# A change to a kernel

A Trainium2 kernel in raw Bass. Each change is traced through the code before it is run; then its result is given, and at the end why.

## The inputs

From the reference program:

~~~python
D_MODEL = 1024
BATCH = 1
SEQ = 256
DEPTH = 2
MEM_LEN = 256
HEAD_DIM = 64
EPS = 1e-6
A_WIDTH = D_MODEL // 2
A_HEADS = A_WIDTH // HEAD_DIM
MOBA_BLOCK = 256
MOBA_TOPK = 3
MOBA_QCHUNK = 64
B_HEADS = 4
B_VW = D_MODEL // 4
B_DV = B_VW // B_HEADS
B_DK = B_DV // 2
B_KW = B_HEADS * B_DK
GATE_RANK = 16
GATE_TEMP = 16.0
GLA_CHUNK = 64
M_WIDTH = D_MODEL // 4
M_HEADS = 4
M_DH = M_WIDTH // M_HEADS
IN_SPLITS = (A_WIDTH, A_WIDTH, A_WIDTH, A_WIDTH,
             B_KW, B_KW, B_VW, B_VW, GATE_RANK,
             M_WIDTH, M_WIDTH)
IN_PROJ = sum(IN_SPLITS)
CHUNK = 64
N_MIXERS = 2
D_FF = 256 * ((8 * D_MODEL // 3 + 255) // 256)
RMS_EPS = 1e-6
L2_EPS = 1e-6
SC_WIDTH = 3
GDN_HEAD_DIM = 128
GDN_K_HEADS = D_MODEL // 128
GDN_V_HEADS = 2 * GDN_K_HEADS
GDN_KEY_DIM = GDN_K_HEADS * GDN_HEAD_DIM
GDN_VAL_DIM = GDN_V_HEADS * GDN_HEAD_DIM
GDN_CONV_WIDTH = 4
GDN_CONV_DIM = 2 * GDN_KEY_DIM + GDN_VAL_DIM
GDN_IN_DIM = GDN_CONV_DIM + GDN_VAL_DIM + 2 * GDN_V_HEADS
def setup_inputs(seed=0):
    out = dict(first_inputs(seed))
    for name, value in second_inputs(seed + 1).items():
        if name != "x":
            out[name + "_2"] = value
    return out
def setup_inputs(seed=0):
    import zlib
    import numpy as np
    out = dict(_drawn_inputs(seed))
    spreads = {}
    factors = {'g_q_moba': 8.0,
     'g_k_moba': 8.0,
     'b_gate_up': 2.892,
     'g_gla_out': 5.729,
     'g_mem': 8.0,
     'g_q_mem': 8.0,
     'g_k_mem': 8.0,
     'gdn_dt_bias_2': 64.0,
     'gdn_norm_w_2': 35.909,
     'gdn_a_log_2': 8.0}
    for name, (base, spread) in spreads.items():
        noise = np.random.default_rng([zlib.crc32(name.encode()), seed]).standard_normal(out[name].shape)
        drawn = base * np.exp(spread * noise) if base else spread * noise
        out[name] = __import__('jax').numpy.asarray(drawn.astype(out[name].dtype))
    for name, factor in factors.items():
        out[name] = (out[name] * factor).astype(out[name].dtype)
    return out
~~~

## The kernel

This version passes the check below. Parts that the changes do not touch are left out, as marked.

~~~python
import math
import numpy as np
import concourse.bass as bass
from concourse import mybir
from contextlib import ExitStack
F32 = mybir.dt.float32
F32R = mybir.dt.float32r
BF16 = mybir.dt.bfloat16
U8 = mybir.dt.uint8
ACT = mybir.ActivationFunctionType
ALU = mybir.AluOpType
AX = mybir.AxisListType
P = 128
T = 256
TT = T // P
D = 1024
KT = D // P
EPS = 1e-6
RING = 4
SLOT = 2048
LEAD = 2
class Chain:
    def __init__(self, eng, sem):
        self.eng, self.sem, self.n = eng, sem, 0
    def mark(self, ins):
        self.n += 1
        ins.then_inc(self.sem, 1)
# ... lines 28 to 34 left out
        self.sem, self.base = sem, base
# ... lines 36 to 41 left out
        self.w_hi = self.sb("w_hi", [P, RING, SLOT], F32R)
# ... lines 43 to 46 left out
        self.w_lo = self.sb("w_lo", [P, RING, SLOT], F32R)
        self.x = self.sb("x", [P, TT, D])
        self.x_hi = self.sb("x_hi", [P, KT, T], F32R)
        self.x_lo = self.sb("x_lo", [P, KT, T], F32R)
        self.ident = self.sb("ident", [P, P])
# ... lines 52 to 65 left out
        self.A = [self.ps(f"A{i}") for i in range(4)]
        self.G = [self.ps(f"G{i}") for i in range(2)]
        self.M = [self.ps(f"M{i}") for i in range(2)]
        self.raw_full = [self.sem(f"raw_full{i}") for i in range(RING)]
        self.w_hi_ready = self.sem("w_hi_ready")
        self.w_lo_ready = self.sem("w_lo_ready")
        self.unit_used = self.sem("unit_used")
# ... lines 73 to 82 left out
        self.sizes = []
    def columns(self, ap, width=P, side=0):
# ... lines 85 to 90 left out
    def vectors(self, name, l, width=P):
# ... lines 92 to 96 left out
    def sb(self, name, shape, dt=F32):
        t = self.ctx.enter_context(self.nc.sbuf_tensor(self.prefix + name, shape, dt))
        size = {BF16: 2, U8: 1}.get(dt, 4) * math.prod(shape[1:])
        if size % 64:
            self.ctx.enter_context(self.nc.sbuf_tensor(self.prefix + name + "_end", [P, 64 - size % 64], U8))
        return t
# ... lines 103 to 109 left out
        sem, base = self.shared[name]
# ... lines 111 to 114 left out
class Walk:
    def __init__(self, net, eng, chain_sem=None):
        self.net, self.eng, self.u = net, eng, 0
        self.chain = Chain(eng, chain_sem) if chain_sem is not None else None
    def load(self, dst_dims, src):
        u, net = self.u, self.net
        if u >= RING:
            self.eng.wait_ge(net.unit_used, u - RING + 1)
        k, m = dst_dims[0], dst_dims[-1]
        for piece in range(2):
            if len(dst_dims) == 2:
                assert k % 2 == 0
                dst = net.raw[:, u % RING, piece * k * m // 2:(piece + 1) * k * m // 2]
                dst = dst.rearrange("p (k n) -> p k n", k=k // 2)
                part = src[:, piece * k // 2:(piece + 1) * k // 2, :]
            else:
                dst = net.raw[:, u % RING, 0:k * 2 * m].rearrange("p (k g n) -> p k g n", k=k, g=2)[:, :, piece, :]
                part = src[:, :, piece, :]
            self.eng.dma_start(dst, part).then_inc(net.raw_full[u % RING], 16)
        self.u += 1
    def split_hi(self, half=None):
        net, v, act = self.net, self.u, self.eng
# ... lines 137 to 141 left out
        act.wait_ge(net.raw_full[v % RING], 32 * (v // RING + 1))
        if v >= RING:
            act.wait_ge(net.unit_used, v - RING + 1)
        ins = act.activation(net.w_hi[:, v % RING, part], net.raw[:, v % RING, part], ACT.Copy)
        if half != 0:
            ins.then_inc(net.w_hi_ready, 1)
    def split_lo(self, half=None):
        net, v, dve = self.net, self.u, self.eng
# ... lines 150 to 155 left out
        ins = dve.tensor_tensor(net.w_lo[:, v % RING, part], net.raw[:, v % RING, part],
                                net.w_hi[:, v % RING, part].bitcast(F32), ALU.subtract)
        if half != 0:
            ins.then_inc(net.w_lo_ready, 1)
    def piece(self, u, x_hi, x_lo, k0, nk, width, pieces, tt, c, ks, out, start, stop):
        net, pe = self.net, self.eng
        n = nk * pieces * width
        assert net.sizes[u] == n, (u, net.sizes[u], n)
        hi = net.w_hi[:, u % RING, 0:n].rearrange("p (k c n) -> p k c n", k=nk, c=pieces)
        lo = net.w_lo[:, u % RING, 0:n].rearrange("p (k c n) -> p k c n", k=nk, c=pieces)
# ... lines 166 to 172 left out
    def unit(self, x_hi, x_lo, k0, nk, width, banks, start, stop, pieces=1, quarter=None, ahead=0):
        net, u, pe = self.net, self.u + ahead, self.eng
        if not quarter:
            pe.wait_ge(net.w_lo_ready, u + 1)
        for tt in range(TT) if quarter is None else [quarter // 2]:
            for c in range(pieces):
                ks = range(nk) if quarter is None else range(quarter % 2 * nk // 2, (quarter % 2 + 1) * nk // 2)
# ... lines 180 to 185 stand in the diff
        net, pe = self.net, self.eng
        for tt in range(TT):
            for h in range(2):
                pe.wait_ge(*pre.lo(pre.groups.index((tt, h)) + 1))
                for q in range(2):
                    if pre.joined and (tt, h, q) in ((0, 1, 0), (0, 1, 1)):
                        pre.turn(pe, 2 + q)
                    self.unit(net.x_hi, net.x_lo, 4 * h, 4, 512, banks, h == 0, h == 1, quarter=2 * tt + q,
                              ahead=h if tt == 0 else 0)
    def last_units(self, post, parts):
        net, pe = self.net, self.eng
        u = self.u
        for tt in range(TT):
            for n, (x_hi, x_lo, k0, ready) in enumerate(parts):
                if tt == 0:
                    pe.wait_ge(net.w_lo_ready, u + n + 1)
                    if ready is not None:
                        pe.wait_ge(*ready)
                for c in range(2):
# ... lines 205 to 208 left out
                    if n == len(parts) - 1 and tt == 1 and post.then is not None:
                        if c == 1:
                            mm.then_inc(net.unit_used, 1)
                        post.then.turn(pe, c)
                if tt == 1 and (n < len(parts) - 1 or post.then is None):
                    mm.then_inc(net.unit_used, 1)
        self.u += len(parts)
class Pre:
    def __init__(self, net, name, g, before, x=None, x_hi=None, x_lo=None):
        self.net, self.g = net, g
# ... lines 219 to 226 left out
        self.hi = net.shared_sem("pre_x_hi", 4)
        self.lo = net.shared_sem("pre_x_lo", 4)
        self.r_ready = net.shared_sem("pre_r", 1)
        self.x = net.x if x is None else x
        self.x_hi = net.x_hi if x_hi is None else x_hi
        self.x_lo = net.x_lo if x_lo is None else x_lo
        self.banks = [net.G[0], net.G[1], net.M[0], net.M[1]]
    def part(self, m, n):
        tt, h = self.groups[n]
        return m[:, 4 * h:4 * h + 4, tt * P:(tt + 1) * P]
    def turn(self, pe, n):
        tt, h = self.groups[n]
# ... lines 239 to 258 left out
        tt, h = self.groups[n]
# ... lines 260 to 283 left out
        act, net = w.eng, self.net
        for tt in range(TT):
# ... lines 286 to 295 left out
        self.net, self.g_row, self.scale, self.brow_free = net, g_row, scale, brow_free
# ... lines 297 to 299 left out
        self.r_ready = net.shared_sem("post_r", 2)
# ... lines 301 to 307 left out
        act, net = w.eng, self.net
# ... lines 309 to 315 left out
        act, net = w.eng, self.net
# ... lines 317 to 338 left out
        dve, net = w.eng, self.net
# ... lines 340 to 362 left out
class Ffn:
    def __init__(self, net, name, w_gu, w_dn, pre_g, post_row, before, brow_free):
        self.net, self.w_gu, self.w_dn = net, w_gu, w_dn
# ... lines 366 to 394 left out
        for unit in self.order:
# ... lines 396 to 402 left out
    def banks(self, j):
# ... lines 404 to 409 left out
        net = self.net
# ... lines 411 to 414 left out
    def turn(self, w, j):
        net, pe = self.net, w.eng
        pe.wait_ge(*self.hidden(j + 1))
        bank = self.turn_bank(j)
# ... lines 419 to 424 left out
        net = self.net
# ... lines 426 to 428 left out
        net, pe = self.net, w.eng
# ... lines 430 to 482 left out
        net, dve = self.net, w.eng
        dve.wait_ge(net.unit_used, self.unit_end["g", j, 1])
        for tt in range(TT):
# ... lines 486 to 490 left out
        for tt in range(TT):
# ... lines 492 to 518 left out
HD = 64
HEADS_A, HEADS_M, HEADS_B = 8, 4, 4
DK_B = 32
RANK = 16
LEVELS = [64, 32, 16, 8, 4, 2, 1]
CLAMP = -43.0
CHUNKS = {"b": (2048, 512), "gb": (2560, 256), "rb": (2816, 16), "m": (2832, 512), "qa": (0, 512), "ka": (512, 512),
          "va": (1024, 512), "ga": (1536, 512)}
class Block:
    def __init__(self, net, name, l, dram, gain, before):
        self.net, self.l, self.x_before, self.name = net, l, (before[0] if l else None), name
# ... lines 530 to 535 left out
        self.before = before
# ... lines 537 to 577 left out
        self.evacs = [x[1] for x in self.steps if x[0] == "evac"]
# ... lines 579 to 585 left out
        self.evacuated = s("evacuated", 2 * len(self.evacs))
# ... lines 587 to 589 left out
        self.misc_done = s("misc_done", len(self.misc))
        self.misc_free = s("misc_free", len(self.misc))
# ... lines 592 to 606 left out
        self.u0 = len(net.sizes)
        for x in self.steps:
            if x[0] == "unit" and x[3] == "0":
                net.sizes.append(KT * CHUNKS[x[1]][1] if x[1] in ("gb", "rb") else 4 * 512)
            elif x[0] == "out" and x[3] == "0":
                net.sizes.append(4 * 512)
# ... lines 613 to 619 stand in the diff
        self.cat = net.sb("cat", [P, TT, D])
# ... lines 621 to 626 stand in the diff
        self.zb, self.soft_t = net.sb("zb", [P, T]), net.sb("soft_t", [P, T])
        self.decay = net.sb("decay", [P, T])
# ... lines 629 to 651 left out
        self.xpre = Pre(net, n, self.x_g, self.before)
        self.catT_hi = [net.x_hi, net.x_hi, self.mem_hi, self.mem_hi]
        self.catT_lo = [net.x_lo, net.x_lo, self.mem_lo, self.mem_lo]
    def misc_no(self, step):
        return self.misc.index(step)
# ... lines 657 to 660 left out
    def pool(self, pool):
        net = self.net
        if self.x_before is not None:
            pool.wait_ge(*self.prev.misc_done(len(self.misc)))
# ... lines 665 to 669 left out
    def sp(self, w):
        def cols(m, rows, at, width):
            return m[rows[0]:rows[1], at:at + width].rearrange("(k p) n -> p k n", p=P)
        for step in self.steps:
# ... lines 674 to 680 left out
            elif step[1] in ("gb", "rb"):
                at, width = CHUNKS[step[1]]
# ... lines 683 to 685 left out
    def pe(self, w):
        net, pe = self.net, w.eng
        ident = net.ident
        def take_misc(step):
# ... lines 690 to 692 left out
            elif n >= 2:
                pe.wait_ge(*self.misc_free(n - 1))
# ... lines 695 to 706 left out
        for step in self.steps:
# ... lines 708 to 713 left out
            elif kind == "xpre":
                pe.wait_ge(*self.mempre.gained(4))
                self.xpre.pe(pe)
            elif kind == "unit":
# ... lines 718 to 724 stand in the diff
                banks = [[net.A[i % 3]], [net.A[(i + 1) % 3]]]
# ... lines 726 to 734 stand in the diff
            elif kind == "turn":
                y = step[1]
                bank = take_misc(step)
                if y == "qkb":
# ... lines 739 to 746 stand in the diff
                    first = 2 * int(y[2]) if len(y) == 3 else 0
                    parts = [src[:, :, (first + q) * P:(first + q + 1) * P] for q in range(2)]
                for q, part in enumerate(parts):
                    rows = part.shape[2]
                    for tt in range(TT):
                        mm = pe.transpose(bank[0:rows, q * T + tt * P:q * T + (tt + 1) * P],
                                          part[:, tt, :], ident[:, :])
                mm.then_inc(self.misc_done.sem, 1)
            elif kind == "z":
                bank = take_misc(step)
                pe.wait_ge(*self.misc_free(self.misc_no(("turn", "rb")) + 1))
                pe.wait_ge(*self.small_loaded(32))
                pe.matmul(bank[:, 0:T], self.w_gate[:, :], self.rbT[:, :], start=True, stop=True)\
                  .then_inc(self.misc_done.sem, 1)
            elif kind == "level":
# ... lines 762 to 779 left out
                else:
                    for t in range(TT):
                        tok = slice(t * P, (t + 1) * P)
# ... lines 783 to 798 left out
            elif kind == "score":
                n = int(step[1])
                bank = take_g(step)
                if n < HEADS_A:
                    pe.wait_ge(*self.misc_free(self.misc_no(("turn", "qa1")) + 1))
                    pe.wait_ge(*self.misc_free(self.misc_no(("turn", "ka1")) + 1))
# ... lines 805 to 826 left out
            elif kind == "pv":
                n = int(step[1])
                i = self.item_no(n)
                pe.wait_ge(*self.misc_free(self.misc_no(("pturn", step[1])) + 1))
# ... lines 831 to 836 left out
                if n < HEADS_A:
                    pe.wait_ge(*self.evacuated(2 * self.evacs.index("va") + 2))
# ... lines 839 to 849 left out
            elif kind == "cturn":
# ... lines 851 to 858 left out
                mm.then_inc(self.misc_done.sem, 1)
            elif kind == "out":
                c, h, q = (int(x) for x in step[1:4])
                if h == 1:
                    pe.wait_ge(*self.cat_lo(2))
                    if q == 0:
                        pe.wait_ge(*self.evacuated(2 * len(self.evacs)))
# ... lines 866 to 873 left out
    def act(self, w):
        net, act = self.net, w.eng
        for step in self.steps:
# ... lines 877 to 881 left out
            elif kind == "rms":
                self.mempre.act_r(w, self.r_mem)
                self.xpre.act_r(w)
            elif kind == "hi":
                w.split_hi(int(step[1]))
            elif kind == "evac":
                c = step[1]
                i = 2 * self.evacs.index(c)
# ... lines 890 to 897 stand in the diff
                    act.activation(self.y[c][:, tt, :], net.A[(i + tt) % 3][:, 0:width], ACT.Copy,
                                   scale=r[:, tt:tt + 1]).then_inc(self.evacuated.sem, 1)
            elif kind == "norm1":
# ... lines 901 to 903 left out
                w.chain(act.activation(self.ssh[:, i, 0:n], self.ssh[:, i, 0:n], ACT.Ln,
                                       scale=1.0 / HD, bias=EPS))
# ... lines 906 to 911 stand in the diff
                if kind == "cturn":
                    g = int(step[1])
                    act.activation(self.catT_hi[g][:, 2 * g:2 * g + 2, :], bank[:, :], ACT.Copy)\
                       .then_inc(self.misc_free.sem, 1)
                    continue
                if kind == "pturn":
                    n = int(step[1])
                    width = (3 if n < HEADS_A else 4) * P
                    ins = act.activation(self.PT[:, self.item_no(n) % 2, 0:width], bank[:, 0:width], ACT.Copy)
                elif kind == "z":
                    ins = act.activation(self.zb[:, :], bank[:, 0:T], ACT.Identity, bias=self.b_gate)
# ... lines 923 to 930 stand in the diff
                    first = 2 * int(y[2]) if len(y) == 3 else 0
                    ins = act.activation(dst[:, first:first + 2, :], bank[:, :], ACT.Copy,
                                         scale=self.head_g[y[0:2]])
                ins.then_inc(self.misc_free.sem, 1)
            elif kind == "decay":
                act.wait_ge(*self.misc_free(self.misc_no(("z",)) + 1))
# ... lines 937 to 944 left out
            elif kind == "gate1":
# ... lines 946 to 949 left out
                if step[1] != "a":
                    w.chain.sync()
                    w.chain(act.activation(g, g, ACT.Ln, bias=1.0))
                    act.activation(g, g, ACT.Exp, scale=-1.0).then_inc(self.sigm.sem, 1)
            elif kind in ("gate_ln", "gate_exp"):
# ... lines 955 to 958 left out
                else:
                    act.activation(g, g, ACT.Exp, scale=-1.0).then_inc(self.sigm.sem, 1)
# ... lines 961 to 978 left out
        for step in self.steps:
# ... lines 980 to 983 left out
    def dve(self, w):
        net, dve = self.net, w.eng
        w.chain.mark(dve.memset(self.ones[:, :], 1.0))
        w.chain(dve.memset(self.att[:, :, :, :], 0.0))
        for step in self.steps:
# ... lines 989 to 995 left out
            elif kind == "norm1":
# ... lines 997 to 1000 left out
                if y != "gla":
                    c = {"mk": "mem", "qm": "m"}.get(y, y)
                    dve.wait_ge(*self.evacuated(2 * self.evacs.index(c) + 2))
# ... lines 1004 to 1010 left out
            elif kind == "norm2":
# ... lines 1012 to 1015 left out
                for tt in range(TT):
                    s = src[:, tt, :].rearrange("p (h d) -> p h d", d=HD)
                    r = self.ssh[:, i, tt * heads:(tt + 1) * heads].unsqueeze(2).to_broadcast([P, heads, HD])
                    ins = dve.tensor_tensor(s, s, r, ALU.mult)
# ... lines 1020 to 1025 stand in the diff
                w.chain(dve.scalar_tensor_tensor(out=self.soft_t[:, :], in0=self.zb[:, :], scalar=0.0,
                                                 in1=self.soft_t[:, :], op0=ALU.min, op1=ALU.subtract))
                w.chain(dve.tensor_tensor_scan(self.decay[:, :], self.ones[:, :], self.soft_t[:, :], 0.0,
                                               ALU.mult, ALU.add))
# ... lines 1030 to 1037 left out
            elif kind == "spread":
                dve.wait_ge(*self.b_exp(1))
                dve.wait_ge(*self.misc_free(self.misc_no(("turn", "qkb")) + 1))
# ... lines 1041 to 1046 left out
            elif kind == "gate1":
                y, g = self.gate_src[step[1]]
                c = {"b": "gb", "m": "m", "a": "ga"}[step[1]]
                dve.wait_ge(*self.evacuated(2 * self.evacs.index(c) + 2))
# ... lines 1051 to 1151 left out
class Conv:
    def __init__(self, net, name, dram, gain, before, brow_free):
        self.net = net
# ... lines 1155 to 1161 left out
        self.width = taps.shape[0]
# ... lines 1163 to 1191 left out
    def banks(self, n):
        A = self.net.A
        return (A[0], A[1]) if n % 2 == 0 else (A[2], A[3])
    def pe(self, w):
        net, pe = self.net, w.eng
        if not self.pre.joined:
            self.pre.pe(pe)
        for step in self.steps:
# ... lines 1200 to 1213 left out
            elif kind in ("turncv", "turnb"):
                half = int(step[1])
                src, banks, sem, ready = (self.cvs, net.G, self.cv_turned, self.cv) if kind == "turncv" \
# ... lines 1217 to 1236 left out
    def act(self, w):
        net, act = self.net, w.eng
        if not self.pre.joined:
            self.pre.act(w)
        for step in self.steps:
# ... lines 1242 to 1259 left out
            elif kind == "turncv":
                half = int(step[1])
                for pair in range(2):
# ... lines 1263 to 1265 left out
                    for kk in range(2):
                        k = 4 * half + 2 * pair + kk
                        at = (self.width - 1) * KT + k
                        ins = act.activation(self.t[:, 2 * pair + kk, :],
                                             net.G[pair][:, kk * T:(kk + 1) * T], ACT.Copy,
                                             scale=self.taps[:, at:at + 1])
# ... lines 1272 to 1284 left out
        net, dve = self.net, w.eng
        if not self.pre.joined:
            self.pre.dve(w)
        for step in self.steps:
# ... lines 1289 to 1336 left out
NQ = 4
class Gdn:
    def __init__(self, net, name, dram, gain, before, brow_free):
        self.net, self.name = net, name
# ... lines 1341 to 1347 left out
        self.width, self.ctiles = taps.shape[0], taps.shape[1] // P
# ... lines 1349 to 1351 left out
        self.evacuated = s("evacuated")
        self.ba = {x: s(f"ba_{x}") for x in ("act", "dve", "pe")}
        self.a3_pe = s("a3_written")
        self.a3_act = s("a3_read_act")
# ... lines 1356 to 1375 left out
        self.o_sq, self.o_r, self.o_ready = s("o_sq"), s("o_r"), s("o_ready")
# ... lines 1377 to 1380 left out
        for c in self.chunks:
            net.sizes += [KT * 32] if c == "ba" else [4 * 512] * 2
        net.sizes += [4 * 512] * 8
        self.post.end = len(net.sizes)
        self.steps = [tuple(x.split(":")) for x in self.schedule()]
        self.evacs = [x[1] for x in self.steps if x[0] == "evac"]
        self.silus = [x[1] for x in self.steps if x[0] == "silu" and x[2] == "0"]
# ... lines 1388 to 1394 stand in the diff
        z = [c for c in self.chunks if c[0] == "z"]
        def add_core(i):
# ... lines 1397 to 1403 left out
        def quarter(unit, extras):
            steps.append(unit)
            if extras and extras[0].startswith("evac"):
                steps.append(extras.pop(0))
            core()
# ... lines 1409 to 1415 stand in the diff
        turned_at = {(10, 2): ["ot:0"], (10, 4): ["ot:1"], (11, 1): ["ot:2"], (11, 2): ["ot:3"]}
        for n, c in enumerate(conv + z):
            if n == 0:
                continue
            slots = [[] for _ in range(2 * NQ)]
# ... lines 1421 to 1427 stand in the diff
                    slots[1], slots[2] = [f"vt:{two}:0"], [f"vt:{two}:1"]
                else:
                    slots[1:4] = [f"l2:{two}"], [f"norm:{two}:0"], [f"norm:{two}:1"]
# ... lines 1431 to 1464 left out
    def u_of(self, c):
        return self.u[:, [x for x in self.evacs if x != "ba"].index(c) % 2]
    def tensors(self, net):
# ... lines 1468 to 1471 left out
        self.yba = net.sb("gd_ba", [P, TT, 32])
# ... lines 1473 to 1480 left out
        self.before = net.sb("gd_before", [P, P])
# ... lines 1482 to 1486 left out
            o_hi, o_lo = (net.sb(f"gd_o_{n}", [P, GV // 2, T], F32R) for n in ("hi", "lo"))
# ... lines 1488 to 1491 left out
        self.QK = [self.QK_all[g // 4][:, 4 * (g % 4):4 * (g % 4) + 4, :] for g in range(GH)]
        self.MT = [self.MT_all[g // 4][:, 4 * (g % 4):4 * (g % 4) + 4, :] for g in range(GH)]
# ... lines 1494 to 1499 stand in the diff
        self.vn = self.X
        self.S = self.MT
        self.qs = self.Tm
    def pool(self, pool):
        net = self.net
        self.post.pool(pool)
        for dst, src in zip((self.a_row, self.dt_row, self.n_row), self.rows_dram):
# ... lines 1507 to 1516 left out
        def masked(m, g, lev):
            return pool.tensor_tensor(m, self.MT[g], net.level_f[:, lev, :].unsqueeze(1).to_broadcast([P, 4, P]),
                                      ALU.mult).then_inc(self.c_pool[g % 2].sem, 1)
        def solve(half):
            D, inv = self.D, self.D_inv
# ... lines 1522 to 1535 left out
        for step in self.steps:
# ... lines 1537 to 1554 left out
        sem, per = {"pe": (self.c_pe, 12), "act": (self.c_act, 8), "dve": (self.c_dve, 6),
                    "pool": (self.c_pool, 4)}[engine]
# ... lines 1557 to 1570 left out
    def a3_take(self, eng, step):
        n = self.a3.index(step)
        if n:
            kinds = [x[0] if x[0] == "ot" else "dve" if x[0] in ("conv", "qk") else "act" for x in self.a3[:n]]
            sem = {"dve": self.a3_dve, "act": self.a3_act, "ot": self.o_lo_ready}[kinds[-1]]
            eng.wait_ge(*sem(kinds.count(kinds[-1])))
        return self.net.A[3]
    def a3_ready(self, eng, step):
        eng.wait_ge(*self.a3_pe(self.a3.index(step) + 1))
    def pe(self, w):
        net, pe = self.net, w.eng
        ident = net.ident
        if not self.pre.joined:
            self.pre.pe(pe)
        for step in self.steps:
            kind = step[0]
            if kind == "first":
                w.first_units(self.pre, [[net.A[0]], [net.A[1]]])
            elif kind == "unit":
# ... lines 1590 to 1604 stand in the diff
                    for t in range(TT):
                        mm = pe.matmul(bank[:, t * GV:(t + 1) * GV], self.tri[:, :], self.g[:, t, :],
                                       start=True, stop=True)
                    mm.then_inc(self.a3_pe.sem, 1)
                elif step[1] == "2":
                    bank = self.a3_take(pe, step)
                    pe.matmul(bank[:, T:T + GV], ident[:, P - 1:P].to_broadcast([P, P]), self.G[:, 0, :],
                              start=True, stop=True).then_inc(self.a3_pe.sem, 1)
            elif kind == "conv":
                c, part = step[1], int(step[2])
                bank = self.a3_take(pe, step)
                pe.wait_ge(*self.evacuated(2 * self.evacs.index(c) + 2))
# ... lines 1617 to 1622 left out
                mm.then_inc(self.a3_pe.sem, 1)
            elif kind == "norm":
# ... lines 1625 to 1627 left out
                pe.matmul(bank[:, :], self.ones[:, :],
                          self.sg[:, 2 * part:2 * part + 2, :].rearrange("p k t -> p (k t)"),
                          start=True, stop=True).then_inc(self.a3_pe.sem, 1)
            elif kind == "kk":
# ... lines 1632 to 1634 left out
                pe.wait_ge(*self.ba["act"](2))
# ... lines 1636 to 1646 left out
            elif kind == "qk":
# ... lines 1648 to 1656 left out
                mm.then_inc(self.a3_pe.sem, 1)
            elif kind == "vt":
# ... lines 1659 to 1663 left out
                mm.then_inc(self.a3_pe.sem, 1)
# ... lines 1665 to 1695 left out
    def core_pe(self, pe, g, x):
        net = self.net
# ... lines 1698 to 1732 left out
        elif x == "p0":
            pe.wait_ge(*dve(3))
            pe.wait_ge(*self.a3_act(self.vt_read(g)))
# ... lines 1736 to 1764 left out
        step = ("vt", f"v{g // 2}", "1")
        n = self.a3.index(step)
        return len([x for x in self.a3[:n + 1] if x[0] not in ("conv", "qk", "ot")])
    def act(self, w):
        net, act = self.net, w.eng
        if not self.pre.joined:
            self.pre.act(w)
        for step in self.steps:
            kind = step[0]
            if kind == "first":
                w.split_hi()
                self.pre.act_r(w)
                act.wait_ge(*self.pre.r_ready(1))
                w.split_hi()
            elif kind in ("unit", "out"):
                if int(step[-1]) < 2:
                    w.split_hi(int(step[-1]))
            elif kind == "evac":
                c = step[1]
# ... lines 1784 to 1800 stand in the diff
                    w.chain(act.activation(self.beta[:, :, :], self.beta[:, :, :], ACT.Ln, bias=1.0))
                    w.chain(act.activation(self.beta[:, :, :], self.beta[:, :, :], ACT.Exp, scale=-1.0))
                    w.chain(act.activation(self.tb[:, :, :], self.g[:, :, :], ACT.Abs))
                    w.chain(act.activation(self.tb[:, :, :], self.tb[:, :, :], ACT.Exp, scale=-1.0))
                    w.chain.mark(act.activation(self.tb[:, :, :], self.tb[:, :, :], ACT.Ln, bias=1.0))
                    act.activation(self.a_row[:, :], self.a_row[:, :], ACT.Exp).then_inc(sem.sem, 1)
                elif step[1] == "1":
# ... lines 1808 to 1814 stand in the diff
                    self.a3_ready(act, step)
                    act.activation(self.tail[:, :], net.A[3][:, T:T + GV], ACT.Copy).then_inc(self.a3_act.sem, 1)
                elif step[1] == "3":
                    act.wait_ge(*self.ba["dve"](3))
                    act.activation(self.tail[:, :], self.tail[:, :], ACT.Exp).then_inc(sem.sem, 1)
            elif kind == "conv":
# ... lines 1821 to 1823 left out
                if n and part == 0:
                    before = self.silus[n - 1]
                    if before[0] == "v":
                        act.wait_ge(*self.a3_act(self.act_reads(("vt", before, "1"))))
# ... lines 1828 to 1846 left out
            elif kind == "norm":
                self.a3_ready(act, step)
                half = self.sg[:, 2 * int(step[2]):2 * int(step[2]) + 2, :].rearrange("p k t -> p (k t)")
                act.activation(half, net.A[3][:, :], ACT.Ln, bias=EPS).then_inc(self.a3_act.sem, 1)
                act.wait_ge(*self.a3_act(self.act_reads(step)))
                act.activation(half, half, ACT.Exp, scale=-0.5).then_inc(self.rsq.sem, 1)
# ... lines 1853 to 1916 left out
    def act_reads(self, step):
        n = self.a3.index(step)
        return len([x for x in self.a3[:n + 1] if x[0] not in ("conv", "qk", "ot")])
    def ctile(self, c):
        return {"q": 0, "k": GH, "v": 2 * GH}[c[0]] + 4 * int(c[1])
    def core_act(self, w, g, x):
        net, act = self.net, w.eng
# ... lines 1924 to 1935 left out
        elif x == "p0":
            act.wait_ge(*pe(8))
            w.chain.mark(act.activation(self.kn[:, i, :], bg[:, tile(2)], ACT.Copy))
            for j in range(2):
                h = 2 * g + j
                ins = act.activation(self.vn[i][:, j, :], bg[:, tile(j)], ACT.Copy,
                                     scale=self.beta[:, 0, h:h + 1])
# ... lines 1943 to 1946 left out
        elif x == "p2":
            act.wait_ge(*pe(10))
            act.wait_ge(*dve(5))
            for j in range(2):
                h = 2 * g + j
                ins = act.activation(self.qs[i][:, j, :], bg[:, tile(2 + j)], ACT.Copy,
                                     scale=self.eG[:, 1, h:h + 1])
        elif x == "p3":
            act.wait_ge(*pe(11))
            for j in range(2):
                h = 2 * g + j
                ins = act.activation(self.vn[i][:, 2 + j, :], bm[:, tile(j)], ACT.Copy,
                                     scale=self.beta[:, 1, h:h + 1])
# ... lines 1960 to 1962 left out
    def dve(self, w):
        net, dve = self.net, w.eng
        if not self.pre.joined:
            self.pre.dve(w)
        for step in self.steps:
# ... lines 1968 to 1971 left out
            elif kind in ("unit", "out"):
                if int(step[-1]) >= 2:
                    w.split_lo(int(step[-1]) - 2)
# ... lines 1975 to 1981 stand in the diff
                                      self.dt_row[:, :].unsqueeze(1).to_broadcast([P, TT, GV]), ALU.add)\
                       .then_inc(sem.sem, 1)
                    dve.wait_ge(*self.ba["act"](1))
# ... lines 1985 to 1992 left out
                elif step[1] == "2":
                    dve.wait_ge(*self.a3_act(self.act_reads(step)))
# ... lines 1995 to 2026 left out
            elif kind == "norm":
# ... lines 2028 to 2031 left out
                dst = (self.qT if c[0] == "q" else self.kT)[:, first:first + 2, :].rearrange("p k t -> p (k t)")
                dve.scalar_tensor_tensor(out=dst, in0=self.t[:, half, :].rearrange("p k t -> p (k t)"),
                                         scalar=P ** -0.5 if c[0] == "q" else 1.0,
                                         in1=self.sg[:, half, :].rearrange("p k t -> p (k t)"),
                                         op0=ALU.mult, op1=ALU.mult).then_inc(self.l2.sem, 1)
# ... lines 2037 to 2121 left out
        net, dve = self.net, w.eng
# ... lines 2123 to 2125 left out
        sem = self.c_dve[i]
# ... lines 2127 to 2167 left out
def program(nc, dram, out, only=None):
    with ExitStack() as ctx:
        net = Net(nc, ctx, dram)
        x_in, out_t = dram["x"][0].rearrange("(t p) d -> p t d", p=P), out[0].rearrange("(t p) d -> p t d", p=P)
        phases, before, brow_free = [], (net.x_in, 16, "columns"), None
# ... lines 2173 to 2310 left out
~~~

## The check

Each version is built for the chip and then run in the instruction-level simulator with its race detector on. The run must end, and the outputs must be finite and agree with the reference within bounds. A version can fail by a data race, a semaphore race, a deadlock, NaN or inf, wrong values, a read of memory that it has not written, or a refusal by the build. The simulator fills memory that was never written with NaN and refuses most reads of bytes that still belong to an earlier tile.

## Change 1, to the kernel above

~~~diff
--- before.py
+++ after.py
@@ -180,6 +180,22 @@
                 mm = self.piece(u, x_hi, x_lo, k0, nk, width, pieces, tt, c, ks, banks[tt][c][:, 0:width],
                                 start, stop)
         if quarter in (None, 3):
+            mm.then_inc(net.unit_used, 1)
+            self.u += 1
+    def turned_unit(self, x_hi, x_lo, nk, width, bank, quarter):
+        net, u, pe = self.net, self.u, self.eng
+        n = nk * width
+        assert net.sizes[u] == n, (u, net.sizes[u], n)
+        hi = net.w_hi[:, u % RING, 0:n].rearrange("p (k n) -> p k n", k=nk)
+        lo = net.w_lo[:, u % RING, 0:n].rearrange("p (k n) -> p k n", k=nk)
+        if quarter == 0:
+            pe.wait_ge(net.w_lo_ready, u + 1)
+        out = bank[0:width, 0:T]
+        for k in range(quarter * nk // 4, (quarter + 1) * nk // 4):
+            pe.matmul(out, hi[:, k, :], x_hi[:, k, :], start=k == 0, stop=False)
+            pe.matmul(out, lo[:, k, :], x_hi[:, k, :], start=False, stop=False)
+            mm = pe.matmul(out, hi[:, k, :], x_lo[:, k, :], start=False, stop=k == nk - 1)
+        if quarter == 3:
             mm.then_inc(net.unit_used, 1)
             self.u += 1
     def first_units(self, pre, banks):
@@ -613,7 +629,7 @@
         self.u_out = len(net.sizes) - 4
     def tensors(self, net):
         self.y = {c: net.sb(f"y_{c}", [P, TT, w]) for c, w in
-                  (("mem", 512), ("b", 512), ("gb", 256), ("rb", 16), ("m", 512), ("qa", 512),
+                  (("mem", 512), ("b", 512), ("gb", 256), ("m", 512), ("qa", 512),
                    ("ka", 512), ("va", 512))}
         self.y["ga"] = self.y["qa"]
         self.gate = net.sb("gate", [P, TT, D])
@@ -621,6 +637,7 @@
         self.qaT, self.kaT = net.sb("qaT", [P, 4, T]), net.sb("kaT", [P, 4, T])
         self.qmT, self.kmT = net.sb("qmT", [P, 2, T]), net.sb("kmT", [P, 2, T])
         self.qbT, self.kbT = net.sb("qbT", [P, T]), net.sb("kbT", [P, T])
+        self.y_rb = net.sb("y_rb", [RANK, T])
         self.rbT = net.sb("rbT", [RANK, T])
         self.w_gate = net.sb("w_gate", [RANK, P])
         self.g_gla = net.sb("g_gla", [P, HD])
@@ -718,7 +735,7 @@
                 c, h, q = step[1], int(step[2]), int(step[3])
                 i = 2 * self.evacs.index(c)
                 if h == 0 and q % 2 == 0:
-                    if i + q // 2 > 2:
+                    if i + q // 2 > 2 and (c != "rb" or q == 0):
                         pe.wait_ge(*self.evacuated(i + q // 2 - 2))
                     elif i + q == 0 and self.x_before is not None:
                         pe.wait_ge(*self.x_before(1))
@@ -726,9 +743,11 @@
                 if c == "mem":
                     pe.wait_ge(*self.mempre.lo(self.mempre.groups.index((q // 2, h)) + 1))
                     w.unit(self.mem_hi, self.mem_lo, 4 * h, 4, 512, banks, h == 0, h == 1, quarter=q)
-                elif c in ("gb", "rb"):
-                    if c == "rb" and q == 0:
+                elif c == "rb":
+                    if q == 0:
                         pe.wait_ge(*self.xpre.lo(4))
+                    w.turned_unit(net.x_hi, net.x_lo, KT, RANK, banks[0][0], q)
+                elif c == "gb":
                     w.unit(net.x_hi, net.x_lo, 0, KT, CHUNKS[c][1], banks, True, True, quarter=q)
                 else:
                     w.unit(net.x_hi, net.x_lo, 4 * h, 4, 512, banks, h == 0, h == 1, quarter=q)
@@ -739,8 +758,8 @@
                     pe.wait_ge(*self.evacuated(2 * self.evacs.index("b") + 2))
                     parts = [self.y["b"][:, :, 0:P], self.y["b"][:, :, P:2 * P]]
                 elif y == "rb":
-                    pe.wait_ge(*self.evacuated(2 * self.evacs.index("rb") + 2))
-                    parts = [self.y["rb"][:, :, :]]
+                    pe.wait_ge(*self.xpre.r_ready(1))
+                    parts = [net.r[:, :].unsqueeze(2).to_broadcast([P, TT, RANK])]
                 else:
                     src = self.src[y[0:2]][0]
                     pe.wait_ge(*self.normed(self.norms.index(y[0:2]) + 1))
@@ -890,8 +909,12 @@
                 act.wait_ge(net.unit_used, self.unit_end(c))
                 if c == "mem":
                     act.wait_ge(*self.xpre.r_ready(1))
-                elif c == "rb":
-                    act.wait_ge(*self.xpre.r_ready(1))
+                if c == "rb":
+                    for tt in range(TT):
+                        tok = slice(tt * P, (tt + 1) * P)
+                        act.activation(self.y_rb[:, tok], net.A[i % 3][0:RANK, tok], ACT.Copy)\
+                           .then_inc(self.evacuated.sem, 1)
+                    continue
                 width = self.y[c].shape[2]
                 r = self.r_mem if c == "mem" else net.r
                 for tt in range(TT):
@@ -906,6 +929,8 @@
                 act.activation(self.ssh[:, i, 0:n], self.ssh[:, i, 0:n], ACT.Exp, scale=-0.5)\
                    .then_inc(self.rhead.sem, 1)
             elif kind in ("turn", "z", "pturn", "cturn"):
+                if step == ("turn", "rb"):
+                    continue
                 m = self.misc_no(step)
                 bank = net.M[m % 2]
                 act.wait_ge(*self.misc_done(m + 1))
@@ -923,8 +948,6 @@
                 elif step[1] == "qkb":
                     w.chain.mark(act.activation(self.qbT[:, :], bank[:, 0:T], ACT.Copy, scale=DK_B ** -0.5))
                     ins = act.activation(self.kbT[:, :], bank[:, T:2 * T], ACT.Copy)
-                elif step[1] == "rb":
-                    ins = act.activation(self.rbT[:, :], bank[0:RANK, 0:T], ACT.Copy)
                 else:
                     y = step[1]
                     dst = {"qa": self.qaT, "ka": self.kaT, "qm": self.qmT, "mk": self.kmT}[y[0:2]]
@@ -1020,6 +1043,12 @@
                     if tt == 0:
                         w.chain.mark(ins)
                 ins.then_inc(self.normed.sem, 1)
+            elif step == ("turn", "rb"):
+                m = self.misc_no(step)
+                dve.wait_ge(*self.evacuated(2 * self.evacs.index("rb") + 2))
+                dve.wait_ge(*self.misc_done(m + 1))
+                dve.tensor_tensor(self.rbT[:, :], self.y_rb[:, :], net.M[m % 2][0:RANK, 0:T], ALU.mult)\
+                   .then_inc(self.misc_free.sem, 1)
             elif kind == "decay":
                 dve.wait_ge(net.consts, net.masks_at)
                 dve.wait_ge(*self.soft(1))
@@ -1388,7 +1417,7 @@
         self.norms = [x for x in self.steps if x[0] == "norm"]
         self.l2s = [x[1] for x in self.steps if x[0] == "l2"]
         self.a3 = [x for x in self.steps if x[0] in ("conv", "norm", "vt", "ba", "qk", "ot")]
-        self.a3 = [x for x in self.a3 if (x[0] != "ba" or x[1] in "12") and (x[0] != "ot" or int(x[1]) < 4)]
+        self.a3 = [x for x in self.a3 if (x[0] != "ba" or x[1] in "t12") and (x[0] != "ot" or int(x[1]) < 4)]
     def schedule(self):
         steps, cores = [], [[], []]
         conv = [c for c in self.chunks if c[0] in "qkv"]
@@ -1409,7 +1438,7 @@
             steps.extend(extras)
         steps += ["first:k0", "evac:k0"]
         for q in range(NQ):
-            quarter(f"unit:ba:0:{q}", ["evac:ba", "ba:0"] if q == 3 else [])
+            quarter(f"unit:ba:0:{q}", ["evac:ba"] if q == 3 else [])
         blocks = {(3, 0): ["blocks:0"], (3, 3): ["gather:0"], (4, 2): ["solved:0"], (4, 5): ["spread:0"],
                   (4, 1): ["blocks:1"], (4, 4): ["gather:1"], (5, 3): ["solved:1"], (5, 6): ["spread:1"]}
         core_at = {(5, 2): 0, (6, 7): 1, (8, 4): 2, (9, 7): 3}
@@ -1421,7 +1450,7 @@
             one = conv[n - 1] if 1 <= n <= len(conv) else None
             two = conv[n - 2] if 2 <= n <= len(conv) + 1 else None
             if n == 1:
-                slots[3], slots[7] = ["ba:1"], ["ba:2", "ba:3"]
+                slots[0], slots[3], slots[7] = ["ba:t", "ba:0"], ["ba:1"], ["ba:2", "ba:3"]
             if two:
                 slots[0] = [f"silu:{two}:2"]
                 if two[0] == "v":
@@ -1494,6 +1523,7 @@
         self.ML, self.Tm, self.U, self.X = (
             [net.sb(f"gd_{n}{i}", [P, 4, P]) for i in range(2)] for n in ("ML", "T", "U", "X"))
         self.D, self.D_inv = net.sb("gd_D", [P, 16, 16]), net.sb("gd_Dinv", [P, 16, 16])
+        self.baT = self.D[0:32, :, :].rearrange("p r c -> p (r c)")
         self.D_part = net.sb("gd_Dpart", [P, 64])
         self.o_hi, self.o_lo = [o_hi, net.x_hi], [o_lo, net.x_lo]
         self.ot_banks = [net.A[3]] * 4 + [net.G[0], net.M[0], net.G[1], net.M[1]]
@@ -1590,15 +1620,22 @@
                 c, h, q = step[1], int(step[2]), int(step[3])
                 n = self.evacs.index(c)
                 i = 2 * n
-                if q % 2 == 0 and h == 0 and i + q // 2 > 2:
+                if q % 2 == 0 and h == 0 and i + q // 2 > 2 and (c, q) != ("ba", 2):
                     pe.wait_ge(*self.evacuated(i + q // 2 - 2))
                 banks = [[net.A[i % 3]], [net.A[(i + 1) % 3]]]
                 if c == "ba":
-                    w.unit(net.x_hi, net.x_lo, 0, KT, 32, banks, True, True, quarter=q)
+                    w.turned_unit(net.x_hi, net.x_lo, KT, 32, banks[0][0], q)
                 else:
                     w.unit(net.x_hi, net.x_lo, 4 * h, 4, 512, banks, h == 0, h == 1, quarter=q)
             elif kind == "ba":
-                if step[1] == "1":
+                if step[1] == "t":
+                    bank = self.a3_take(pe, step)
+                    pe.wait_ge(*self.evacuated(4))
+                    for t in range(TT):
+                        mm = pe.transpose(bank[:, t * 32:(t + 1) * 32], self.baT[:, t * P:(t + 1) * P],
+                                          ident[0:32, 0:32])
+                    mm.then_inc(self.a3_pe.sem, 1)
+                elif step[1] == "1":
                     bank = self.a3_take(pe, step)
                     pe.wait_ge(*self.ba["dve"](2))
                     pe.wait_ge(*self.masks(1))
@@ -1784,17 +1821,28 @@
                 n = self.evacs.index(c)
                 act.wait_ge(net.unit_used, self.u0 + (2 * n + 1 if n else 2))
                 if c == "ba":
-                    dst = self.yba
-                else:
-                    dst = self.u_of(c)
-                    if c[0] == "z" and int(c[1]) >= 2:
-                        act.wait_ge(*self.o_ready(int(c[1]) - 1))
+                    for tt in range(TT):
+                        tok = slice(tt * P, (tt + 1) * P)
+                        act.activation(self.baT[:, tok], net.A[2 * n % 3][0:32, tok], ACT.Copy)\
+                           .then_inc(self.evacuated.sem, 1)
+                    continue
+                dst = self.u_of(c)
+                if c[0] == "z" and int(c[1]) >= 2:
+                    act.wait_ge(*self.o_ready(int(c[1]) - 1))
                 for tt in range(TT):
                     act.activation(dst[:, tt, :], net.A[(2 * n + tt) % 3][:, 0:dst.shape[2]], ACT.Copy,
                                    scale=net.r[:, tt:tt + 1]).then_inc(self.evacuated.sem, 1)
             elif kind == "ba":
                 sem = self.ba["act"]
-                if step[1] == "0":
+                if step[1] == "t":
+                    self.a3_ready(act, step)
+                    for t in range(TT):
+                        ins = act.activation(self.yba[:, t, :], net.A[3][:, t * 32:(t + 1) * 32], ACT.Copy,
+                                             scale=net.r[:, t:t + 1])
+                        if t == 0:
+                            w.chain.mark(ins)
+                    ins.then_inc(self.a3_act.sem, 1)
+                elif step[1] == "0":
                     act.wait_ge(*self.ba["dve"](1))
                     act.wait_ge(*self.small_loaded(48))
                     w.chain(act.activation(self.beta[:, :, :], self.beta[:, :, :], ACT.Exp, scale=-1.0))
@@ -1808,7 +1856,7 @@
                     self.a3_ready(act, step)
                     act.activation(self.G[:, :, :], net.A[3][:, 0:TT * GV].rearrange("p (t h) -> p t h", t=TT),
                                    ACT.Copy).then_inc(self.a3_act.sem, 1)
-                    act.wait_ge(*self.a3_act(1))
+                    act.wait_ge(*self.a3_act(self.act_reads(step)))
                     w.chain(act.activation(self.eG[:, :, :], self.G[:, :, :], ACT.Exp))
                     act.activation(self.neG[:, :, :], self.eG[:, :, :], ACT.Copy, scale=-1.0).then_inc(sem.sem, 1)
                 elif step[1] == "2":
@@ -1975,7 +2023,7 @@
             elif kind == "ba":
                 sem = self.ba["dve"]
                 if step[1] == "0":
-                    dve.wait_ge(*self.evacuated(4))
+                    dve.wait_ge(*self.a3_act(1))
                     dve.wait_ge(*self.small_loaded(48))
                     w.chain.mark(dve.tensor_scalar(self.beta[:, :, :], self.yba[:, :, 0:GV], CLAMP, None, ALU.max))
                     dve.tensor_tensor(self.g[:, :, :], self.yba[:, :, GV:2 * GV],
~~~

### Trace

1. The diff in order.
   - `turned_unit` is new. It writes `bank[0:width, 0:T]` over four quarters of two k each, with weights stationary and x moving.
   - Block tensors: `y["rb"]` goes and `y_rb` [16, 256] comes.
   - Block PE: the bank wait is skipped for rb q=2; rb calls `turned_unit` on A[i%3]; `("turn","rb")` now transposes a broadcast of `net.r`.
   - Block ACT: rb is evacuated unscaled in two column halves, and its turn copy is skipped.
   - Block DVE: `rbT = y_rb * M` and the increment of `misc_free`.
   - Gdn: "t" joins `a3`; `ba:t` and `ba:0` move to slot 0 of chunk n=1; `baT` aliases `D`; the PE bank wait is dropped for ba q=2; `ba:t` is added on PE and ACT; the a3 counts become 1 and `act_reads`.

2. `turned_unit`. For rb, n = 8·16 = 128 = KT·16. For ba, n = 256 = KT·32, so the assert holds. Quarter 0 runs k=0,1 with start at k=0. Quarter 1 runs 2,3. Quarter 3 runs 6,7, stops at k=7 and increments `unit_used` once. Stationary is [128,16] or [128,32], moving is [128,256], and the output is 1 KiB of one 2 KiB bank. The first hi matmul starts the whole output; lo·hi and hi·lo accumulate. No other printed step writes that A bank between the quarters. Sums match the old ones, transposed.

3. Does x arrive before q=0? For rb, `pe.wait_ge(*self.xpre.lo(4))` stands. For ba, `first_units` has already waited for all four groups. Weights wait at `w_lo_ready, u + 1`. Closed.

4. Gdn banks. k0 is n=0, with evacuations 1 and 2. ba is n=1, i=2, A[2], with evacuations 3 and 4, both reading A[2]. At ba q=0, 2 > 2 is false, as before. The next chunk has i=4: q=0 writes A[1] and waits for `evacuated(2)`, k0's second read. q=2 writes A[2] and waits only for `evacuated(3)`, yet ba's second read is number 4. Does PE write under that read? Slot 0 of this chunk is `ba:t`, placed after q=0, whose PE code does `pe.wait_ge(*self.evacuated(4))`. PE passes it before q=2, so the gap is covered.

5. Gdn values. `D` is [P,16,16], so `D[0:32]` flattens to [32,256]. Each transpose takes [32,128] with `ident[0:32,0:32]` into [128,32] of A[3], at columns 0 and 32. ACT scales by `net.r[:, t:t+1]`, per token on partitions, as the old evacuation did. ACT had already waited for `r_ready(1)` at `first`. `mark` takes the t=0 instruction and `a3_act` the last, so no increment is doubled.

6. Counts on `a3_act`. With `ba:t` first, `dve.wait_ge(*self.a3_act(1))` is its read. `ba:1` was hard-coded 1 and now uses `act_reads`, giving 2 when only `ba:t` precedes it among ACT reads. `a3_take`, `vt_read` and `ba:2` all count through `self.a3`, which includes "t" everywhere. Slots left out could place a conv before `ba:t`, but conv is not counted as an ACT read.

7. `D` reuse. Blocks begin at (3,0), chunks after `ba:t`; the gates derive from yba, which derives from the transposes. Pool's start-up lines 1507 to 1516 are left out, so an early write of `D` there cannot be checked.

8. Block banks. rb sits in one bank A[i%3], read by both evacuations i+1 and i+2. q=0 waits for `evacuated(i-2)` when i > 2, its bank's last reader. The next chunk has i+2: q=0 takes A[(i+2)%3] and waits for `evacuated(i)`, which is right. q=2 takes A[i%3] and waits for `evacuated(i+1)`, one short of rb's second read. The old PE turn step waited for both rb evacuations; that wait is removed. Which line covers it now? PE at `z` waits for `misc_free` of the rb turn, and DVE gives that only after `self.evacuated(2 * self.evacs.index("rb") + 2)`. So the order holds if z stands before the next chunk's q=2. The schedule, lines 537 to 577, is left out. This is the weakest place: a PSUM race if z comes later.

9. `misc_free` now has two incrementing engines. Can ACT's next increment stand in for DVE's? If z follows the rb turn directly in `misc`, z's matmul waits for DVE's increment first, and ACT waits for z's `misc_done`. If another item lies between, PE lets it run on `misc_free(n-1)`, and ACT's increment could satisfy z's wait. Toward earlier items, DVE waits for rb's evacuations, which follow on ACT whatever ACT handled before them; that covers predecessors standing before evac rb. The list order is not printed.

10. The rb turn. `net.r[:, :].unsqueeze(2).to_broadcast([P, TT, RANK])` gives parts [128,16] of stride 0, and the file already feeds PE a broadcast of `ident`. The output is [16,128] twice, covering M[0:16,0:256]. PE waits for `xpre.r_ready(1)`. DVE reads one SBUF input and one PSUM input, both from partition 0; the Trainium skill allows one tensor input from PSUM. `y_rb` is written by ACT and waited for through `evacuated`, M through `misc_done`. Values equal raw rb times r.

11. The removed ACT wait for r at rb. If mem is evacuated first, its kept `xpre.r_ready(1)` covers later scaled evacuations on the same engine. Index 0 for mem fits the printed tuple, and rb alone carries `xpre.lo(4)`, fitting the first x chunk after it. No remaining printed line reads `y["rb"]`.

12. Forecast: a pass is slightly favoured. The riskiest new access is the next Block chunk's write to A[i%3] after rb; it is closed by z's `misc_free` wait only if z comes early, as rb's place as first x chunk suggests. The shared `misc_free` ranks second. Were the hidden order otherwise, a PSUM data race would come first.

Verdict before the run: it passes the check (chance of passing: 56 in 100).

### Result

The version failed with a data race.

~~~text
PsumBankConflict: PSUM bank conflict (core 0): PE WRITE(A2) and the earlier Activation READ(A2) both use PSUM bank 2, partitions 0-31, and nothing orders them: the earlier instruction is Activation instruction #50 and engine PE is only synchronized with Activation instructions through #49.
Prior Instruction I-1140 : ACT Activation out=[dt.float32@block0_y_rb_set+128:[[256, 16], [1, 128]]] in=[dt.float32@A2_set+128:[[512, 16], [1, 128]], 0, 1, 0] func=ActivationFunctionType.Copy  update:S[block_evacuated]++1
Current Instruction I-6170 :  PE Matmult wait:S[block_evacuated]>=3 out=[dt.float32@A2_set:[[512, 128], [1, 512]]] in=[dt.float32r@w_hi_set+6144:[[8192, 128], [1, 512]], dt.float32r@x_hi_set+128:[[2048, 128], [1, 128]]] start_tensor_calc=True stop_tensor_calc=False tile_size=(128, 128) tile_position=(0, 0) 
~~~

## Trying a fix

Step 8 found this fault. The message fixes `i` = 2 for rb: both reads use A2, and the second is evacuation 4. The following chunk has `i` = 4, so at q=2 its `evacuated(i + q // 2 - 2)` is the printed wait for 3. That wait must count 4.

~~~diff
--- before.py
+++ after.py
@@ -737,5 +737,6 @@
                 if h == 0 and q % 2 == 0:
                     if i + q // 2 > 2 and (c != "rb" or q == 0):
-                        pe.wait_ge(*self.evacuated(i + q // 2 - 2))
+                        late = 1 if q == 2 and self.evacs[i // 2 - 1] == "rb" else 2
+                        pe.wait_ge(*self.evacuated(i + q // 2 - late))
                     elif i + q == 0 and self.x_before is not None:
                         pe.wait_ge(*self.x_before(1))
~~~

The chunk after rb now waits at q=2 for evacuation 4, the last read of A2. ACT issues evacuations 3 and 4 in one step, so the larger count adds no dependency on a later step. Gdn's matching write is already behind `evacuated(4)` in `ba:t`. The remaining risk is step 9: `misc_free` is incremented by DVE and ACT, and the order of the turns in the left-out schedule could make a count ambiguous. Chance of passing: 74 in 100.

The patched version passed the check.

The run confirms that the raised count orders the second read of A2 before the next chunk's tt=1 product and that it brings no deadlock; the patched version was not run on a chip. The patch cures the fault and keeps the whole change. It gives up no overlap that was safe, since both copies read A2. It does not show that step 9's order of `misc_free` increments holds in general.

## Why change 1 failed

The rule, that a wait must cover the last reader of the bank, comes from the code and the message. Before the change rb's two evacuations read two banks, so the first increment alone freed the bank that the next chunk's q=2 writes. The rb turn's PE wait for both evacuations, which the change also took away, stood beside that.

A chip is exposed too. The Trainium skill's PSUM page says a TensorE write and a ScalarE read in one bank and quadrant at once raise `PSUM_COLLISION` and spoil the read; PE could also overwrite unread values. Not run on a chip.

The trace in hindsight. Step 12's forecast went wrong, not step 8. Step 8 found the short count and saw that the PE turn wait was gone. It accepted z's `misc_free` wait as cover only if z comes first, and named a PSUM race otherwise. No printed line puts z ahead of the next chunk's q=2, yet step 12 favoured a pass on what rb's place "suggests". The placement of rb as first x chunk does not fix where z stands. The message, in which PE is synchronized with ACT only through #49, shows that z's wait did not come before that write.

Step 4 shows the contrast: in Gdn, `pe.wait_ge(*self.evacuated(4))` in `ba:t`, at slot 0, covers the same short count, so that side needed no edit.

Step 9's suspicion, two engines incrementing `misc_free`, is untouched in the patched version, which ran clean in the simulator.

To carry over. When a change moves two evacuations from two PSUM banks into one, recompute which increment marks each bank's last read and compare it with every later writer's wait. Count a wait elsewhere as cover only if printed lines place it before that write.
